# A change to a kernel

A Trainium2 kernel in Tile. Each change is traced through the code before it is run; then its result is given, and at the end why.

## The inputs

From the reference program:

~~~python
D_MODEL = 2048
BATCH = 1
SEQ = 256
DEPTH = 1
ATTN_WIDTH = D_MODEL // 2
CONV_WIDTH = D_MODEL - ATTN_WIDTH
HEAD_DIM = 128
N_HEADS = ATTN_WIDTH // HEAD_DIM
IN_COLS = 3 * ATTN_WIDTH + 2 * CONV_WIDTH
BLOCK = 256
TOP_BLOCKS = 3
Q_CHUNK = 16
CONV_K = 31
N_BUCKETS = 32
MAX_DISTANCE = 128
N_GROUPS = 4
EXPERTS_PER_GROUP = 8
N_EXPERTS = N_GROUPS * EXPERTS_PER_GROUP
EXPERT_TOP_K = 2
D_EXPERT = 256
PLE_DIM = 256
ALPHA = (2 * DEPTH) ** 0.25
BETA = (8 * DEPTH) ** -0.25
LN_EPS = 1e-5
kernel_name = "hymba_moba_conformer_hmoe_deepnorm"
_drawn_inputs = setup_inputs
def setup_inputs(seed: int = 0) -> dict:
    key = jax.random.key(seed)
    ks = jax.random.split(key, 24)
    f32 = jnp.float32
    nrm = lambda k, shape, s: jax.random.normal(k, shape, f32) * s
    return {
        "x": nrm(ks[0], (BATCH, SEQ, D_MODEL), 1.0),
        "p": nrm(ks[1], (DEPTH, BATCH, SEQ, PLE_DIM), 1.0),
        "w_in": nrm(ks[2], (DEPTH, D_MODEL, IN_COLS), D_MODEL ** -0.5),
        "conv_w": nrm(ks[3], (DEPTH, CONV_K, CONV_WIDTH), CONV_K ** -0.5),
        "conv_b": nrm(ks[4], (DEPTH, CONV_WIDTH), 0.02),
        "conv_ln_g": 1.0 + nrm(ks[5], (DEPTH, CONV_WIDTH), 0.02),
        "conv_ln_b": nrm(ks[6], (DEPTH, CONV_WIDTH), 0.02),
        "w_out": nrm(ks[7], (DEPTH, ATTN_WIDTH + CONV_WIDTH, D_MODEL), BETA * D_MODEL ** -0.5),
        "rel_bias": nrm(ks[8], (N_BUCKETS, N_HEADS), 0.5),
        "ln1_g": 1.0 + nrm(ks[9], (DEPTH, D_MODEL), 0.02),
        "ln1_b": nrm(ks[10], (DEPTH, D_MODEL), 0.02),
        "router_g_w": nrm(ks[11], (DEPTH, D_MODEL, N_GROUPS), D_MODEL ** -0.5),
        "router_g_b": nrm(ks[12], (DEPTH, N_GROUPS), 0.01),
        "router_e_w": nrm(ks[13], (DEPTH, D_MODEL, N_EXPERTS), D_MODEL ** -0.5),
        "router_e_b": nrm(ks[14], (DEPTH, N_EXPERTS), 0.01),
        "expert_w_gu": nrm(ks[15], (DEPTH, N_EXPERTS, D_MODEL, 2 * D_EXPERT), D_MODEL ** -0.5),
        "expert_w_down": nrm(ks[16], (DEPTH, N_EXPERTS, D_EXPERT, D_MODEL), BETA * D_EXPERT ** -0.5),
        "ln2_g": 1.0 + nrm(ks[17], (DEPTH, D_MODEL), 0.02),
        "ln2_b": nrm(ks[18], (DEPTH, D_MODEL), 0.02),
        "ple_w": nrm(ks[19], (DEPTH, PLE_DIM, D_MODEL), 0.5 * PLE_DIM ** -0.5),
        "ple_gate_w": nrm(ks[20], (DEPTH, D_MODEL, D_MODEL), D_MODEL ** -0.5),
    }
def setup_inputs(seed=0):
    import zlib
    import numpy as np
    out = dict(_drawn_inputs(seed))
    spreads = {}
    factors = {'conv_b': 3.532,
     'conv_ln_g': 6.003,
     'conv_ln_b': 5.896,
     'router_g_b': 6.491,
     'router_e_b': 5.383,
     'ln2_g': 2.909,
     'ln2_b': 2.928}
    for name, (base, spread) in spreads.items():
        noise = np.random.default_rng([zlib.crc32(name.encode()), seed]).standard_normal(out[name].shape)
        drawn = base * np.exp(spread * noise) if base else spread * noise
        out[name] = __import__('jax').numpy.asarray(drawn.astype(out[name].dtype))
    for name, factor in factors.items():
        out[name] = (out[name] * factor).astype(out[name].dtype)
    return out
~~~

## The kernel

This version passes the check below. Parts that the changes do not touch are left out, as marked.

~~~python
from contextlib import ExitStack, contextmanager
from itertools import product
import numpy as np
import concourse.bass as bass
import concourse.tile as tile
from concourse import mybir
from concourse._compat import with_exitstack
F32 = mybir.dt.float32
F32R = mybir.dt.float32r
I32 = mybir.dt.int32
AF = mybir.ActivationFunctionType
ALU = mybir.AluOpType
AX = mybir.AxisListType
SP = mybir.EngineType.SP
P = 128
T = 256
NT = 2
D = 2048
KT = D // P
NH = 8
CT = 8
CONV_K = 31
NE = 32
EPG = 8
NG = 4
CH = 512
NCH = D // CH
NB = 32
EPS = 1e-5
ALPHA = 2.0 ** 0.25
SCALE = P ** -0.5
RING = 7
RESIDENT = 0
AHEAD = 0
PAIRS = (((15, 32), (3, 128), "resident"), ((7, 64), (9, 64), 0), ((19, 32), (4, 128), 1),
         ((11, 64), (13, 64), None), ((23, 32), (5, 128), 2), ((27, 32), (6, 128), None))
W1 = 5
AFF_LATE = 300
WOUT = ((0, (0, 1)), (1, (0, 1)), (2, (0, 1)), (0, (2, 3)), (1, (2, 3)), (2, (2, 3)), (3, (0, 1, 2, 3)))
TAPS = 1.6
STEPS = 2.5
XS = 1
DENSE_EVERY = 4
FIRST_EVERY = 2
GS = (2, 2)
XTB = 8
TMB = 3
OSB = 4
WARM = (0, 20)
SCB = 3
UB = 6
PTB = 1
WSB = 3
def _t5_bucket(n):
    n = np.maximum(n, 0)
    me = NB // 2
    nf = np.maximum(n, me).astype(np.float32)
    large = me + (np.log(nf / np.float32(me)) / np.log(128 / me) * (NB - me)).astype(np.int32)
    large = np.minimum(large, NB - 1)
    return np.where(n < me, n, large)
def _constants():
    cols, where = [], {}
    def put(name, a):
        full = np.zeros((P, a.shape[1]), np.float32)
        full[: a.shape[0]] = a
        where[name] = (sum(c.shape[1] for c in cols), a.shape[1])
        cols.append(full)
    p = np.arange(P)
    put("ident", np.eye(P))
    put("ones", np.ones((P, P)))
    put("tri", (p[:, None] < p[None, :]).astype(np.float32))
    put("st64", (p[:, None] % 64 == np.arange(64)[None]).astype(np.float32))
    put("st32", (p[:, None] % 32 == np.arange(32)[None]).astype(np.float32))
    put("iota1", np.tile(1 + np.arange(P), (P, 1)))
    put("descg", np.tile(NG - np.arange(NG), (P, 1)))
    put("desce", np.tile(NE - np.arange(NE), (P, 1)))
    e = np.arange(NE)
    put("desce1", np.tile(NE - e + 64, (P, 1)))
    put("kmul", np.full((P, NE), NE))
    put("kneg", np.full((P, NE), -NE))
    last = (e == RESIDENT).astype(np.float32) * 1e5
    put("kdiff", (e + last)[:, None] - (e + last)[None])
    put("iota0", np.tile(e, (NE, 1)))
    put("ecol", e[:, None])
# ... lines 85 to 90 left out
    put("bucket", oh)
    return np.concatenate(cols, 1).astype(np.float32), where
_CONST, _CW = _constants()
_CE = _CW["avg"][0]
_SMALLS = (("convw", CT * CONV_K), ("convb", CT), ("clng", CT), ("clnb", CT), ("relb", NH),
           ("rw", KT * 36), ("rb", 36), ("g1c", KT), ("b1c", KT), ("g2c", KT), ("b2c", KT), ("pT", 2 * T))
_SW, _o = {}, 0
for _n, _s in _SMALLS:
    _SW[_n] = (_o, _s)
    _o += _s
_SN = _o
_SE = _SW["rw"][0]
_RN = _SW["pT"][0] - _SE
@with_exitstack
def tile_trunk(ctx, tc, xT, x, smalls, consts, win_m, win_v, wout, lnrows,
               gu, dn, plew, wgate, out):
    nc = tc.nc
    PE, ACT, DVE, POOL = nc.tensor, nc.scalar, nc.vector, nc.gpsimd
    @contextmanager
    def later(off):
        p = tc.cur_priority
        tc.cur_priority = p + off
        yield
        tc.cur_priority = p
    base = ctx.enter_context(tc.tile_pool(name="base", bufs=1))
    ringp = ctx.enter_context(tc.tile_pool(name="ring", bufs=RING))
    ps = ctx.enter_context(tc.tile_pool(name="ps", bufs=1, space=bass.MemoryType.PSUM))
    dram = ctx.enter_context(tc.tile_pool(name="dram", bufs=1, space=bass.MemoryType.DRAM))
    wsp = ctx.enter_context(tc.tile_pool(name="ws", bufs=WSB))
    rp = ctx.enter_context(tc.tile_pool(name="rp", bufs=1, side="right"))
    NC1 = _CE
    cst = base.tile([P, NC1], F32, name="cst")
    z = [base.tile([P, D], F32, name=f"z{t}") for t in range(NT)]
    epsc = base.tile([P, 1], F32, name="epsc")
    DVE.memset(epsc, EPS)
    stA, stB, stS, stH = (ExitStack() for _ in range(4))
    mp = ctx.enter_context(tc.tile_pool(name="mp", bufs=1, side="right"))
    ap = stA.enter_context(tc.tile_pool(name="ap", bufs=1))
    cst2 = ap.tile([P, _CONST.shape[1] - NC1], F32, name="cst2")
    sml = ap.tile([P, _SE], F32, name="sml")
    def C(name):
        o, n = _CW[name]
        return cst[:, o:o + n] if o < NC1 else cst2[:, o - NC1:o - NC1 + n]
    def S_(name):
        o, n = _SW[name]
        return sml[:, o:o + n]
    def pst(shape, name, tag):
        return ps.tile(shape, F32, tag=tag, bufs={"g": 4, "d": 2, "x": 2}[tag], name=name)
    def load(src, name, into=None):
        t = into or ringp.tile([P, D], F32, tag="ring", name=name)
        nc.sync.dma_start(t, src)
        return t
    def split(src, h, l):
        ACT.copy(h, src)
        return DVE.tensor_tensor(l, src, h.bitcast(F32), op=ALU.subtract)
    taps = []
    due, turn = [0.0], [0]
    rate = [TAPS]
    def step():
        turn[0] = 1 - turn[0]
        i = turn[0] if len(taps) > 1 else 0
        if next(taps[i], taps) is taps:
            taps.pop(i)
    def fill(ins):
        due[0] = min(due[0] + rate[0], 4 * rate[0]) if taps else 0.0
        with tc.issue_after(ins.ins):
            while taps and due[0] >= 1.0:
                due[0] -= 1.0
                step()
    def wsplit(src, name, parts=None):
        h, l = parts or (wsp.tile([P, CH], F32R, tag=f"w{i}", name=f"{name}{i}") for i in "hl")
        fill(split(src, h, l))
        return h, l
    @contextmanager
    def in_order():
# ... lines 166 to 170 left out
        for i in traced[start:]:
            if i.engine in (PE.engine, ACT.engine, DVE.engine):
                if i.engine in prev:
                    tc.add_manual_dep(
# ... lines 175 to 178 left out
    def tok(t):
        return slice(t * P, (t + 1) * P)
    def mm_tok(outs, xh_, xl_, wh, wl, first, last):
        for t, o in enumerate(outs):
            PE.matmul(o, xh_(t), wh, start=first, stop=False)
            PE.matmul(o, xl_(t), wh, start=False, stop=False)
        for t, o in enumerate(outs):
            PE.matmul(o, xh_(t), wl, start=False, stop=last)
    def mm_last(outs, xh_, xl_, items):
        for t, o in enumerate(outs):
            for i, (kt, wh, wl) in enumerate(items):
                PE.matmul(o, xh_(kt, t), wh, start=False, stop=False)
                PE.matmul(o, xl_(kt, t), wh, start=False, stop=False)
                PE.matmul(o, xh_(kt, t), wl, start=False, stop=i == len(items) - 1)
    def warm(n, name):
        if n:
            o = pst([P, CH], f"warm{name}", "x")
            for _ in range(n):
                PE.matmul(o[:, :P], C("ident"), C("ident"), start=True, stop=True)
# ... lines 198 to 210 left out
    wa0 = ringp.tile([P, D], F32, tag="ring", name="wa0")
    wg0 = ringp.tile([P, D], F32, tag="ring", name="wg0")
    xstage = [ringp.tile([P, D], F32, tag="ring", name=f"xT{i}") for i in range(2)]
# ... lines 214 to 218 left out
    xh = [ap.tile([P, 8, T], F32R, name=f"xh{i}") for i in range(2)]
    xl = [ap.tile([P, 8, T], F32R, name=f"xl{i}") for i in range(2)]
    def x_split(q):
        i = q // 2
        for k in range(q % 2 * 4, q % 2 * 4 + 4, XS):
            ks = slice(k, k + XS)
            split(xstage[i].rearrange("p (k t) -> p k t", k=8)[:, ks], xh[i][:, ks], xl[i][:, ks])
    def X(kt):
        return xh[kt // 8][:, kt % 8], xl[kt // 8][:, kt % 8]
    def halves(name):
        return [[mp.tile([P, 2, T], F32R, tag=f"{i}{p}", name=f"{name}{i}{p}") for p in range(KT // 2)] for i in "hl"]
    mixes = halves("mix")
    mixh, mixl = ([m[i // 2][:, i % 2] for i in range(KT)] for m in mixes)
    def quarter(o, w, hf, name, before=None):
        wh, wl = wsplit(w[:, hf * CH:(hf + 1) * CH], f"ws{name}{hf}")
        if before:
            before(hf)
        for k in range(4):
            kt = hf * 4 + k
            a, b = X(kt)
            PE.matmul(o, wh[:, k * P:(k + 1) * P], a, start=kt == 0, stop=False)
            PE.matmul(o, wh[:, k * P:(k + 1) * P], b, start=False, stop=False)
        for k in range(4):
            kt = hf * 4 + k
            PE.matmul(o, wl[:, k * P:(k + 1) * P], X(kt)[0], start=False, stop=kt == KT - 1)
    def projT(m, name, between=(), w=None):
        w = w or load(win_m[m], f"w{name}")
        o = pst([P, CH], f"p{name}", "g")[:, :T]
        for hf in range(4):
            quarter(o, w, hf, name)
            if hf < len(between):
                between[hf]()
        return o
    biasn = ap.tile([P, NH, T], F32, name="biasn")
    def position_bias():
        relm = ap.tile([NB + 1, NH], F32, name="relm")
# ... lines 255 to 258 left out
        wsb = ap.tile([NH, 384], F32, name="wsb")
        ACT.copy(wsb, wps[:NH, :384])
        wdr = dram.tile([NH, P, 384], F32, name="wdr")
# ... lines 262 to 266 left out
    yall = ap.tile([P, CT, T], F32, tag="yall", name="yall")
    cw = S_("convw").rearrange("p (c k) -> p c k", c=CT)
    ysum = ap.tile([P, T], F32, name="ysum")
    def running(total, each, c):
        if c == 1:
            yield DVE.tensor_tensor(total, each[0], each[1], op=ALU.add)
        elif c > 1:
            yield DVE.tensor_tensor(total, total, each[c], op=ALU.add)
    for c in range(CT):
# ... lines 276 to 285 left out
        u = ap.tile([P, ypad + T], F32, tag="u", bufs=UB, name=f"u{c}")
        sg = ap.tile([P, T], F32, tag="sg", bufs=2, name=f"sg{c}")
# ... lines 288 to 292 left out
        def convolve(c, u, y):
            for k in range(1, CONV_K):
                yield DVE.scalar_tensor_tensor(y, u[:, k:k + T], cw[:, c, k:k + 1], y, op0=ALU.mult, op1=ALU.add)
            yield from running(ysum, [yall[:, i] for i in range(CT)], c)
# ... lines 297 to 302 left out
    v = [ap.tile([P, NH * P], F32, name=f"v{t}") for t in range(NT)]
    for c in range(2):
        o = [pst([P, CH], f"pv{c}{t}", "g") for t in range(NT)]
        for g in range(4):
            w = load(win_v[c, g], f"wv{c}{g}")
            for k in range(4):
                kt = g * 4 + k
                wh, wl = wsplit(w[:, k * CH:(k + 1) * CH], f"wsv{c}{kt}")
                a, b = X(kt)
                mm_tok(o, lambda t: a[:, tok(t)], lambda t: b[:, tok(t)], wh, wl, kt == 0, kt == KT - 1)
        for t in range(NT):
            ACT.copy(v[t][:, c * CH:(c + 1) * CH], o[t])
    def conv_norm():
        mean = pst([P, CH], "cmean", "x")[:, :T]
        PE.matmul(mean, C("avg"), ysum, start=True, stop=True)
        sq = [ap.tile([P, ypad + T], F32, tag="u", bufs=UB, name=f"sq{c}")[:, :T] for c in range(CT)]
# ... lines 319 to 324 left out
        crs = ap.tile([P, T], F32, name="crs")
        ctmp = ap.tile([P, T], F32, name="ctmp")
        with tc.issue_after(last_exp[0].ins):
            rstd_of(cvar, crs, ctmp, None)
        yield
        for c in range(CT):
            yield DVE.tensor_tensor(yall[:, c], yall[:, c], crs, op=ALU.mult)
            cs = ap.tile([P, T], F32, tag="sg", bufs=2, name=f"cs{c}")
            with tc.issue_after(last_exp[0].ins):
                last_swish[:] = [
                    ACT.activation(cs, yall[:, c], AF.Silu, bias=S_("clnb")[:, c:c + 1], scale=S_("clng")[:, c:c + 1])]
            yield split(cs, mixh[NH + c], mixl[NH + c])
    last_exp = []
    class Head:
        def __init__(self, h):
            self.h = h
        def scores(self):
# ... lines 342 to 345 left out
            pr = ap.tile([P, 3 * P], F32, tag="pr", bufs=2, name=f"pr{h}")
            DVE.scalar_tensor_tensor(pr[:, 0:P], s[:, 0:P], SCALE, biasn[:, h, P:T], op0=ALU.mult, op1=ALU.add)
            DVE.scalar_tensor_tensor(pr[:, P:], s[:, P:P + T], SCALE, biasn[:, h], op0=ALU.mult, op1=ALU.add)
            nm = ap.tile([P, 2], F32, tag="nm", bufs=2, name=f"nm{h}")
            DVE.tensor_reduce(nm[:, 0:1], pr[:, 0:P], axis=AX.X, op=ALU.max, negate=True)
            DVE.tensor_reduce(nm[:, 1:2], pr[:, P:], axis=AX.X, op=ALU.max, negate=True)
            sm = ap.tile([P, 2], F32, tag="sm", bufs=2, name=f"sm{h}")
            ACT.activation(pr[:, 0:P], pr[:, 0:P], AF.Exp, bias=nm[:, 0:1], accum_out=sm[:, 0:1])
# ... lines 354 to 358 left out
        def turn(self):
            h = self.h
            tp = pst([P, CH], f"tp{h}", "x")
            for i in range(3):
                PE.transpose(tp[:, i * P:(i + 1) * P], self.pr[:, i * P:(i + 1) * P], C("ident"))
            self.pt = ap.tile([P, 3 * P], F32, tag="pt", bufs=PTB, name=f"pt{h}")
            ACT.copy(self.pt, tp[:, :3 * P])
        def values(self):
            h = self.h
            av = pst([P, CH], f"av{h}", "d")[:, :T]
            hs = slice(h * P, (h + 1) * P)
            PE.matmul(av, v[0][:, hs], self.pt[:, 0:T], start=True, stop=False)
            PE.matmul(av[:, P:], v[1][:, hs], self.pt[:, T:], start=False, stop=True)
            split(av, mixh[h], mixl[h])
    prev = None
    for h in range(NH):
# ... lines 375 to 380 left out
        hd.kT = ap.tile([P, T], F32, tag="kT", bufs=2, name=f"kT{h}")
        ACT.copy(hd.kT, pk)
        pq = projT(h, f"q{h}", between=(prev.values,) if prev else ())
        hd.qT = ap.tile([P, T], F32, tag="qT", bufs=2, name=f"qT{h}")
# ... lines 385 to 390 left out
    def after(first, then):
        for g in first:
            yield from g
        yield from then
    taps[:] = [after(list(taps), conv_norm())]
    rate[0] = STEPS
    def drain():
        while taps:
            step()
    dum = rp.tile([P, 1], F32, name="dum")
    def stats(zt, st, c):
        DVE.bn_stats(st[:, c], zt[:, c * CH:(c + 1) * CH])
    def R_(name):
        o, n = _SW[name]
        return rw[:, o - _SE:o - _SE + n]
    def router_setup():
        nc.sync.dma_start(rw, smalls[:, _SE:_SE + _RN])
        for i, rows in enumerate((lng, lnb)):
            for c in range(NCH):
                nc.sync.dma_start(rows[c], lnrows[i:i + 1, c * CH:(c + 1) * CH].to_broadcast([P, CH]))
                scaled = ACT.mul(rows[c], rows[c], ALPHA)
        with tc.issue_after(scaled.ins):
            ACT.activation(dum, epsc, AF.Sqrt)
        rw3 = R_("rw").rearrange("p (k n) -> p k n", k=KT)
        gW = rw3
        bW = sp.tile([P, NT, 2, 192], F32, tag="S", bufs=1, name="bW")
        bW = bW.rearrange("p a b c -> p (a b c)")[:, :KT * 36].rearrange("p (k n) -> p k n", k=KT)
        DVE.tensor_tensor(bW, rw3, R_("b1c").unsqueeze(2).to_broadcast([P, KT, 36]), op=ALU.mult)
        DVE.tensor_tensor(gW, rw3, R_("g1c").unsqueeze(2).to_broadcast([P, KT, 36]), op=ALU.mult)
        gbs = bp.tile([P, 2, 36], F32, name="gbs")
        DVE.tensor_reduce(gbs[:, 0], gW.rearrange("p k n -> p n k"), axis=AX.X, op=ALU.add)
# ... lines 422 to 426 left out
        gb = bp.tile([P, 2, 36], F32, name="gb")
        ACT.copy(gb, gbp)
        return gW, gb
    outs, kept, held = {}, [], []
    for c, gs in WOUT:
        if c not in outs:
            outs[c] = [pst([P, CH], f"po{c}{t}", "d" if c == 2 else "g") for t in range(NT)]
        for g in gs:
# ... lines 435 to 437 left out
            for k in range(4):
                kt = g * 4 + k
                wh, wl = wsplit(w[:, k * CH:(k + 1) * CH], f"wso{c}{kt}")
                if c == 3 and kt >= KT - WSB:
                    held.append((kt, wh, wl))
                else:
                    mm_tok(outs[c], lambda t: mixh[kt][:, tok(t)], lambda t: mixl[kt][:, tok(t)], wh, wl,
                           kt == 0, kt == KT - 1)
        if held:
            mm_last(outs[c], lambda kt, t: mixh[kt][:, tok(t)], lambda kt, t: mixl[kt][:, tok(t)], held)
        if gs[-1] < 3:
            continue
        if c == 0:
            stA.close()
            sp = stS.enter_context(tc.tile_pool(name="sp", bufs=1))
            bp = stB.enter_context(tc.tile_pool(name="bp", bufs=1))
            rw = bp.tile([P, _RN], F32, name="rw")
            lng = [sp.tile([P, CH], F32, tag="Yh", bufs=4, name=f"lng{c}") for c in range(NCH)]
            lnb = [sp.tile([P, CH], F32, tag="Yl", bufs=4, name=f"lnb{c}") for c in range(NCH)]
            st1 = [bp.tile([P, NCH, 6], F32, name=f"st1{t}") for t in range(NT)]
            gW, gb = router_setup()
            hhp = stH.enter_context(tc.tile_pool(name="hhp", bufs=1, side="right"))
# ... lines 460 to 463 left out
        zT = [sp.tile([P, 2, T], F32, tag="XT", bufs=XTB, name=f"zT{c}{j}") for j in range(2)]
# ... lines 465 to 475 left out
        for t, (c, zT), k in product(range(NT), kept, range(4)):
            kt = c * 4 + k
            PE.matmul(lgp[t], zT[k // 2][:, k % 2, tok(t)], gW[:, kt], start=kt == 0, stop=kt == KT - 1)
        kept = []
    def norm_stats(sts, pool, name):
        mv = pool.tile([P, NT, 2], F32, name=f"mv{name}")
        for t in range(NT):
            DVE.bn_aggr(mv[:, t], sts[t])
        r = pool.tile([P, NT], F32, name=f"r{name}")
        tmp = pool.tile([P, NT], F32, name=f"rt{name}")
        rstd_of(mv[:, :, 1], r, tmp, NT)
        nmr = pool.tile([P, NT], F32, name=f"nmr{name}")
        DVE.scalar_tensor_tensor(nmr, mv[:, :, 0], -1.0, r, op0=ALU.mult, op1=ALU.mult)
        return [(mv[:, t, 0:1], r[:, t:t + 1], nmr[:, t:t + 1]) for t in range(NT)]
    hTh, hTl = halves("hT")
    gbc = rp.tile([P, 4, KT], F32, name="gbc")
    for i, n in enumerate(("g1c", "b1c", "g2c", "b2c")):
        DVE.tensor_copy(gbc[:, i], R_(n))
    def hT(a, kt):
        return lambda t: a[kt // 2][:, kt % 2, tok(t)]
    def first_norm(c):
        cs = slice(c * CH, (c + 1) * CH)
        for t in range(NT):
            ACT.activation(z[t][:, cs], z[t][:, cs], AF.Identity, bias=mvr[t][2], scale=mvr[t][1])
    def turned(c, norm):
        tps_ = []
        for j in range(2):
            tp = pst([P, 2, T], f"tr{norm}{c}{j}", "x")
            for k in range(2):
                kt = c * 4 + j * 2 + k
                for t in range(NT):
                    PE.transpose(tp[:, k, t * P:(t + 1) * P], z[t][:, kt * P:(kt + 1) * P], C("ident"))
            tps_.append(tp)
        return tps_
    def hidden(c, tps_, pool, tag, bufs, norm):
        tmps = []
        for j, tp in enumerate(tps_):
            tmp = pool.tile([P, 2, T], F32, tag=tag, bufs=bufs, name=f"tm{norm}{c}{j}")
            for k in range(2):
                kt = c * 4 + j * 2 + k
                g_, b_ = (gbc[:, 2 * norm + i, kt:kt + 1] for i in range(2))
                if j:
                    DVE.tensor_scalar(tmp[:, k], tp[:, k], g_, b_, op0=ALU.mult, op1=ALU.add)
                else:
                    ACT.activation(tmp[:, k], tp[:, k], AF.Identity, bias=b_, scale=g_)
            tmps.append(tmp)
        yield
        for j, tmp in enumerate(tmps):
            kt = c * 4 + j * 2
            split(tmp, hTh[kt // 2], hTl[kt // 2])
    hz = []
    def first_split(c):
        hz.append(hhp.tile([P, 2, NT, CH], F32R, tag="hh", bufs=4, name=f"hz{c}"))
        for t in range(NT):
            split(z[t][:, c * CH:(c + 1) * CH], hz[c][:, 0, t], hz[c][:, 1, t])
    def first_affine(c):
        cs = slice(c * CH, (c + 1) * CH)
        for t in range(NT):
            DVE.tensor_tensor(z[t][:, cs], z[t][:, cs], lng[c], op=ALU.mult)
            DVE.tensor_tensor(z[t][:, cs], z[t][:, cs], lnb[c], op=ALU.add)
    order = rp.tile([1, NE], I32, name="order")
    comb = rp.tile([P, NT, NE], F32, name="comb")
    def sources(src):
        kind, i = src
        if kind == "static":
            gs = [gu[i, g] for g in range(4)]
            ds_ = [dn[i, k] for k in range(2)]
        else:
            e = nc.values_load(order[0:1, i:i + 1], engines=[SP], min_val=0, max_val=NE - 1,
                               skip_runtime_bounds_check_because="an expert's index from a permutation")
            gs = [gu[bass.ds(e, 1), g].rearrange("o p f -> (o p) f") for g in range(4)]
            ds_ = [dn[bass.ds(e, 1), k].rearrange("o p f -> (o p) f") for k in range(2)]
        return f"{kind[0]}{i}", gs, ds_
    def down_at(k, n):
        o = k * 1024 + n % 2 * CH
        return slice(o, o + CH)
    last_silu = []
    def activate(nat, w, name):
        at = rp.tile([P, T], F32, tag="at", bufs=2, name=f"at{name}")
        last_silu[:] = [ACT.activation(at, nat[:, :T], AF.Silu)]
        DVE.scalar_tensor_tensor(at, at, w, nat[:, T:], op0=ALU.mult, op1=ALU.mult)
        return at
    class Dense:
        def __init__(self, src, cw_):
            self.cw_ = cw_
            self.name, self.gs, self.ds_ = sources(src)
            self.gp, self.ws = {}, {}
            self.at = 0
        def fetch(self, g, into=None):
            self.gp[g] = load(self.gs[g], f"gu{self.name}{g}", into)
        def fetch_down(self):
            self.dp = [load(self.ds_[k], f"dn{self.name}{k}") for k in range(2)]
        def prep(self, kt, parts=None):
            if kt // 4 not in self.gp:
                self.fetch(kt // 4)
            k = kt % 4
            self.ws[kt] = wsplit(self.gp[kt // 4][:, k * CH:(k + 1) * CH], f"wsg{self.name}{kt}", parts)
        def prep_high(self, kt):
            h, l = (wsp.tile([P, CH], F32R, tag=f"w{i}", name=f"wsg{self.name}{kt}{i}") for i in "hl")
            ACT.copy(h, self.gp[kt // 4][:, kt % 4 * CH:(kt % 4 + 1) * CH])
            self.ws[kt] = h, l
        def prep_low(self, kt):
            h, l = self.ws[kt]
            DVE.tensor_tensor(l, self.gp[kt // 4][:, kt % 4 * CH:(kt % 4 + 1) * CH], h.bitcast(F32), op=ALU.subtract)
        def mm(self, kt):
            if kt == 0:
                self.F = [pst([P, CH], f"F{self.name}_{t}", "g") for t in range(NT)]
            wh, wl = self.ws.pop(kt)
            mm_tok(self.F, hT(hTh, kt), hT(hTl, kt), wh, wl,
                   kt == 0, kt == KT - 1)
            self.at = kt + 1
        def first_half(self):
            while self.at < KT:
                kt = self.at
                if kt not in self.ws:
                    self.prep(kt)
                self.mm(kt)
                if self.at % 4 == 0:
                    yield
        def steps(self):
            yield from self.first_half()
            yield from self.down()
        def down(self):
            name = self.name
            ah = rp.tile([P, 2, T], F32R, tag="dah", name=f"dah{name}")
            al = rp.tile([P, 2, T], F32R, tag="dal", name=f"dal{name}")
            for t in range(NT):
                at = activate(self.F[t], self.cw_(t), f"{name}{t}")
                tp = pst([P, 2, P], f"dtp{name}{t}", "x")
                for k in range(2):
                    PE.transpose(tp[:, k], at[:, k * P:(k + 1) * P], C("ident"))
                split(tp, ah[:, :, t * P:(t + 1) * P], al[:, :, t * P:(t + 1) * P])
            if not hasattr(self, "dp"):
                self.fetch_down()
            dp = self.dp
            for n in range(NCH):
                cs = slice(n * CH, (n + 1) * CH)
                o = [pst([P, CH], f"do{name}{n}{t}", "g") for t in range(NT)]
                for k in range(2):
                    wh, wl = wsplit(dp[n // 2][:, down_at(k, n)], f"wsd{name}{n}{k}")
                    mm_tok(o, lambda t: ah[:, k, tok(t)], lambda t: al[:, k, tok(t)], wh, wl, k == 0, k == 1)
                for t in range(NT):
                    DVE.tensor_tensor(z[t][:, cs], z[t][:, cs], o[t], op=ALU.add)
                if n == 1:
                    yield
            yield
    resident = Dense(("static", RESIDENT), lambda t: comb[:, t, RESIDENT:RESIDENT + 1])
    for g in range(4):
        resident.fetch(g, hhp.tile([P, D], F32, tag="hh", bufs=4, name=f"pre{g}"))
    resident.prep(0, [bp.tile([P, CH], F32R, name=f"early{i}") for i in "hl"])
    if AHEAD:
        resident.fetch_down()
    def rt(name, n):
        return bp.tile([P, NT, n], F32, name=name)
    lg = rt("lg", 36)
    perm = bp.tile([NE, NE], F32, name="perm")
    sc = rp.tile([P, 2, NT, NE], F32, name="sc")
    poss = sc[:, 0]
    combs = sc[:, 1]
    def selection():
        G_ = lg[:, :, 0:NG]
        E_ = lg[:, :, NG:]
# ... lines 638 to 642 left out
        gm, gq, gmq, gmask = rt("gm", 1), rt("gq", NG), rt("gmq", 1), rt("gmask", NG)
        DVE.tensor_reduce(gm, G_, axis=AX.X, op=ALU.max)
        ngm = rt("ngm", 1)
        DVE.tensor_scalar(ngm, gm, -1.0, None, op0=ALU.mult)
        for t in range(NT):
            DVE.scalar_tensor_tensor(gq[:, t], G_[:, t], gm[:, t], C("descg"), op0=ALU.is_equal, op1=ALU.mult)
        DVE.tensor_reduce(gmq, gq, axis=AX.X, op=ALU.max)
        for t in range(NT):
            DVE.tensor_scalar(gmask[:, t], gq[:, t], gmq[:, t], -1e30, op0=ALU.is_lt, op1=ALU.mult)
# ... lines 652 to 657 left out
        for t in range(NT):
            DVE.max(mx[:, t], el[:, t])
        for t in range(NT):
            DVE.scalar_tensor_tensor(ka[:, t], el[:, t], mx[:, t, 0:1], C("desce1"), op0=ALU.is_equal, op1=ALU.mult)
            DVE.scalar_tensor_tensor(kb[:, t], el[:, t], mx[:, t, 1:2], C("desce"), op0=ALU.is_equal, op1=ALU.mult)
        DVE.tensor_tensor(ka, ka, kb, op=ALU.add)
        for t in range(NT):
            DVE.max(kx[:, t], ka[:, t])
        for t in range(NT):
            DVE.tensor_scalar(Aas[:, t], ka[:, t], kx[:, t, 1:2], None, op0=ALU.is_ge)
        pg_, rr, gd = rt("pg_", 1), rt("rr", 1), rt("gd", NG)
        def exponentials():
            for t in range(NT):
                ACT.activation(gd[:, t], G_[:, t], AF.Exp, bias=ngm[:, t], accum_out=pg_[:, t])
            for t in range(NT):
                ACT.activation(rr[:, t], mx[:, t, 0:1], AF.Exp, bias=mx[:, t, 1:2], scale=-1.0)
        picked.extend((exponentials, pg_, rr, ka, kx, Aas))
        yield
        D_ = pst([P, CH], "cnt", "d")[:NE, :NE]
# ... lines 677 to 682 left out
        kgt = bp.tile([NE, NE], F32, name="kgt")
        DVE.tensor_scalar(kgt, D_, 0.0, None, op0=ALU.is_gt)
        rank = bp.tile([NE, 1], F32, name="rank")
# ... lines 686 to 691 left out
    def places(pg_, rr, ka, kx, Aas):
        den, c1, c2 = (rt(n, 1) for n in ("den", "c1", "c2"))
        pm, cmb2 = rt("pm", NE), rt("cmb2", NE)
        pos = pst([P, NT, NE], "pos", "x")
        PE.matmul(pos[:, 0], C("tri"), Aas[:, 0], start=True, stop=True)
        PE.matmul(pos[:, 1], C("ones"), Aas[:, 0], start=True, stop=False)
        PE.matmul(pos[:, 1], C("tri"), Aas[:, 1], start=False, stop=True)
        DVE.scalar_tensor_tensor(den, rr, 1.0, pg_, op0=ALU.add, op1=ALU.mult)
        DVE.reciprocal(c1, den)
        DVE.tensor_tensor(c2, c1, rr, op=ALU.mult)
        DVE.scalar_tensor_tensor(pm, pos, 1.0, Aas, op0=ALU.add, op1=ALU.mult)
        for t in range(NT):
            DVE.tensor_scalar(comb[:, t], ka[:, t], kx[:, t, 0:1], c1[:, t], op0=ALU.is_equal, op1=ALU.mult)
            DVE.tensor_scalar(cmb2[:, t], ka[:, t], kx[:, t, 1:2], c2[:, t], op0=ALU.is_equal, op1=ALU.mult)
        DVE.tensor_tensor(comb, comb, cmb2, op=ALU.add)
        yield
        tps = pst([P, CH], "tps", "d")
        for t in range(NT):
            PE.transpose(tps[:NE, t * P:(t + 1) * P], pm[:, t], C("ident"))
            PE.transpose(tps[:NE, T + t * P:T + (t + 1) * P], comb[:, t], C("ident"))
        yield
        tsb = bp.tile([NE, 2 * T], F32, name="tsb")
        ACT.copy(tsb, tps[:NE])
        yield
        srt = pst([P, 2, NT, NE], "srt", "d")
        for i in range(2):
            for t in range(NT):
                PE.matmul(srt[:, i, t], tsb[:, i * T + t * P:i * T + (t + 1) * P], perm, start=True, stop=True)
        DVE.tensor_copy(sc, srt)
        yield
    def gather_steps(blocks, name, info, XT):
        S = sp.tile([P, NT, 2, 192], F32R, tag="S", bufs=1, name=f"S{name}")
        for b, (r0, M) in enumerate(blocks):
            G = P // M
            W = P + 64 if G == 4 else P
            io = C("iota1")[:, :M].unsqueeze(1).to_broadcast([P, G, M])
            Sw = sp.tile([P, NT, P], F32, tag="Sw", name=f"Sw{name}{b}")
            for t in range(NT):
                DVE.tensor_tensor(
                    S[:, t, b, :P].rearrange("p (g m) -> p g m", g=G), io,
                    poss[:, t, r0:r0 + G].unsqueeze(2).to_broadcast([P, G, M]), op=ALU.is_equal)
                if G == 4:
                    DVE.tensor_copy(S[:, t, b, P:W], S[:, t, b, :W - P].bitcast(F32))
                DVE.tensor_tensor(
                    Sw[:, t].rearrange("p (g m) -> p g m", g=G),
                    S[:, t, b, :P].bitcast(F32).rearrange("p (g m) -> p g m", g=G),
                    combs[:, t, r0:r0 + G].unsqueeze(2).to_broadcast([P, G, M]), op=ALU.mult)
            wp = pst([P, 2], f"wp{name}{b}", "x")
            for t in range(NT):
                PE.matmul(wp[:, 0:1], Sw[:, t], C("ones")[:, 0:1], start=t == 0, stop=t == 1)
            w = sp.tile([P, 1], F32, tag="w", bufs=4, name=f"w{name}{b}")
            ACT.copy(w, wp[:, 0:1])
            info.append((r0, M, w, S, f"{name}{b}"))
        yield
        for q in range(8):
            xp = pst([P, 2, T], f"xp{name}{q}", "x")
            for k in range(2):
                kt = q * 2 + k
                i = 0
                o_ = kt % 4 * P
                for t in range(NT):
                    for part in range(2):
                        PE.matmul(xp[:, k].rearrange("p (b s) -> p b s", b=2), hz[kt // 4][:, part, t, o_:o_ + P],
                                  S[:, t, :, :P], start=i == 0, stop=i == 3)
                        i += 1
            xs = sp.tile([P, 2, T], F32, tag="XT", bufs=XTB, name=f"XT{name}{q}")
            kt = 2 * q
            ACT.activation(xs[:, 0], xp[:, 0], AF.Identity, bias=gbc[:, 1, kt:kt + 1], scale=gbc[:, 0, kt:kt + 1])
            kt += 1
            DVE.tensor_scalar(xs[:, 1], xp[:, 1], gbc[:, 0, kt:kt + 1], gbc[:, 1, kt:kt + 1],
                              op0=ALU.mult, op1=ALU.add)
            XT.append(xs)
            yield
    def normed_half(c, j):
        cs = slice(c * CH + j * 256, c * CH + (j + 1) * 256)
        for t in range(NT):
            ACT.activation(z[t][:, cs], z[t][:, cs], AF.Identity, bias=mvr[t][2], scale=mvr[t][1])
    def turn_half(c, j):
        tp = pst([P, 2, T], f"tr0{c}{j}", "x")
        for k, t in product(range(2), range(NT)):
            kt = c * 4 + j * 2 + k
            PE.transpose(tp[:, k, tok(t)], z[t][:, kt * P:(kt + 1) * P], C("ident"))
        return tp
    def scaled_half(c, j, tp, eng):
        tmp = sp.tile([P, 2, T], F32, tag="XT", bufs=XTB, name=f"tm0{c}{j}")
        for k in range(2):
            kt = c * 4 + j * 2 + k
            g_, b_ = (gbc[:, i, kt:kt + 1] for i in range(2))
            if eng[k] == "v":
                DVE.tensor_scalar(tmp[:, k], tp[:, k], g_, b_, op0=ALU.mult, op1=ALU.add)
            else:
                ACT.activation(tmp[:, k], tp[:, k], AF.Identity, bias=b_, scale=g_)
        return tmp
    def high_half(c, j, tmp):
        ACT.copy(hTh[2 * c + j], tmp)
    def low_half(c, j, tmp):
        DVE.tensor_tensor(hTl[2 * c + j], tmp, hTh[2 * c + j].bitcast(F32), op=ALU.subtract)
    picked = []
    with in_order():
        resident.prep_high(1)
        mvr = norm_stats(st1, bp, "n1")
        warm(W1, "r1")
        sel = selection()
        normed_half(0, 0)
        tp0 = turn_half(0, 0)
        normed_half(0, 1)
        tp1 = turn_half(0, 1)
        tm0 = scaled_half(0, 0, tp0, "aa")
        high_half(0, 0, tm0)
        next(sel)
        exponentials, *picked = picked
        exponentials()
        next(sel)
        low_half(0, 0, tm0)
        resident.mm(0)
        tm1 = scaled_half(0, 1, tp1, "aa")
        high_half(0, 1, tm1)
        next(sel)
        resident.prep_low(1)
        resident.mm(1)
        pl_ = places(*picked)
        next(pl_)
        low_half(0, 1, tm1)
        first_norm(1)
        next(pl_)
        next(pl_)
        resident.prep(2)
        next(pl_)
        first = [], []
        gs_ = gather_steps(PAIRS[0][:2], "p0", *first)
        next(gs_)
        tpn = {}
        for kt in range(2, KT + 2):
            c, k = kt // 4, kt % 4
            if kt < KT:
                if kt + 1 < KT:
                    resident.prep(kt + 1)
                resident.mm(kt)
            if k == 0 and c:
                next(gs_)
            if kt in (2, 4):
                first_norm(2 + c)
            if k == 1 and c:
                next(gs_)
            if k == 2 and c + 1 < NCH:
                tps_ = [turn_half(c + 1, j) for j in range(2)]
                tms_ = [scaled_half(c + 1, j, tps_[j], "av") for j in range(2)]
                for j in range(2):
                    high_half(c + 1, j, tms_[j])
                    low_half(c + 1, j, tms_[j])
            if k == 2 and c < NCH:
                first_split(c)
    stB.close()
    stC = ExitStack()
    cp = stC.enter_context(tc.tile_pool(name="cp", bufs=1))
    def settled():
        for c in range(NCH):
            first_affine(c)
            if c % 2:
                yield
        yield from resident.down()
    sums = {}
    def block(info, XT, b, before_down=None, done=None):
        r0, M, w, S, name = info
        G = P // M
        st = {128: None, 64: "st64", 32: "st32"}[M]
        srcs = [sources(("rank", r0 + e)) for e in range(G)]
        folds = []
        for e in range(G):
            _, gs, _ = srcs[e]
            s0 = b * P + e * M
            pg = pst([P, CH], f"pg{name}{e}", "g")
            for g in range(4):
                gp = load(gs[g], f"gu{name}{e}{g}")
                for k in range(4):
                    kt = g * 4 + k
                    j = kt % G
                    PE.matmul(pg[j * M:(j + 1) * M], XT[kt // 2][:, kt % 2, s0:s0 + M],
                              gp[:, k * CH:(k + 1) * CH],
                              start=kt < G, stop=kt >= KT - G, tile_position=(0, j * M) if G > 1 else None)
                yield
            if G > 1:
                pgs = cp.tile([P, CH], F32, tag="pgs", bufs=4, name=f"pgs{name}{e}")
                ACT.copy(pgs, pg)
                folds.append(pgs)
        if G > 1:
            nat = pst([P, CH], f"nat{name}", "g")
            for e in range(G):
                PE.matmul(nat[e * M:(e + 1) * M], C(st), folds[e], start=True, stop=True,
                          tile_position=(0, e * M))
        else:
            nat = pg
        at = activate(nat, w, name)
        tp = pst([P, 2, P], f"atp{name}", "x")
        for k in range(2):
            PE.transpose(tp[:, k], at[:, k * P:(k + 1) * P], C("ident"))
        aT = cp.tile([P, 2, P], F32, tag="aT", bufs=2, name=f"aT{name}")
        DVE.tensor_copy(aT, tp)
        tabs = []
        for n in range(2 if G == 4 else 1):
# ... lines 892 to 894 left out
            sct = cp.tile([P, T], F32R, tag="sct", bufs=SCB, name=f"sct{name}{n}")
# ... lines 896 to 900 left out
        for hf in range(2):
# ... lines 902 to 908 left out
            Yh = {n: sp.tile([P, CH], F32R, tag="Yh", bufs=4, name=f"Yh{name}{n}") for n in ns}
            Yl = {n: sp.tile([P, CH], F32R, tag="Yl", bufs=4, name=f"Yl{name}{n}") for n in ns}
            for e0 in range(0, G, two):
# ... lines 912 to 914 left out
                for e in es:
                    src = srcs[e][2][hf]
                    if final:
                        dp[e] = ringp.tile([P, D], F32, tag="ring", name=f"dn{name}{e}{hf}")
# ... lines 919 to 933 left out
            if closing:
                with in_order():
                    for n in ns:
                        split(dps[n], Yh[n], Yl[n])
                        sct = tabs[n % 2 if G == 4 else 0]
                        for t in range(NT):
# ... lines 940 to 944 left out
                    warm(WARM[1], "n2")
                return
            for n in ns:
                split(dps[n], Yh[n], Yl[n])
            for n in ns:
                for t in range(NT):
                    o = pst([P, CH], f"so{name}{n}{t}", "x")
                    ts_ = slice(t * P, (t + 1) * P)
                    sct = tabs[n % 2 if G == 4 else 0]
                    with tc.issue_after(mmi.ins):
                        PE.matmul(o, sct[:, ts_], Yh[n], start=True, stop=False)
                        PE.matmul(o, sct[:, ts_], Yl[n], start=False, stop=True)
# ... lines 957 to 960 left out
    st2 = [rp.tile([P, NCH, 6], F32, name=f"st2{t}") for t in range(NT)]
    def done(t, c):
        stats(z[t], st2[t], c)
    def dense(side):
        if side == "resident":
            return settled()
        return Dense(("rank", side), lambda t: combs[:, t, side:side + 1]).steps()
    ple = []
    def embedding(pool):
        pT = pool.tile([P, 2, T], F32, name="pT")
        o_ = _SW["pT"][0]
        nc.sync.dma_start(pT, smalls[:, o_:o_ + 2 * T].rearrange("p (k t) -> p k t", k=2))
        pw = [load(plew[k], f"pw{k}") for k in range(2)]
        ple.extend(pool.tile([P, D], F32, name=f"ple{t}") for t in range(NT))
        yield
        for c in range(NCH):
            cs = slice(c * CH, (c + 1) * CH)
            for t in range(NT):
                pl = pst([P, CH], f"pl{c}{t}", "g")
                for k in range(2):
                    PE.matmul(pl, pT[:, k, t * P:(t + 1) * P], pw[k][:, cs], start=k == 0, stop=k == 1)
                ACT.copy(ple[t][:, cs], pl)
            yield
    nxt, coming = [first], [iter(())]
    for i, (b0, b1, side) in enumerate(PAIRS):
        info, XT = nxt[0]
        def ahead():
            if i + 1 < len(PAIRS):
                info, XT = [], []
                nxt[0] = info, XT
                coming[0] = gather_steps(PAIRS[i + 1][:2], f"p{i + 1}", info, XT)
        def gathering(n):
            for _ in range(n):
                next(coming[0], None)
        last = done if i == len(PAIRS) - 1 else None
        if last:
            stH.close()
            gp_ = ctx.enter_context(tc.tile_pool(name="gp", bufs=1, side="right"))
            sd = embedding(gp_)
        s0 = block(info[0], XT, 0, ahead if b0[1] == 32 else None, last if b0[1] == 32 else None)
        s1 = block(info[1], XT, 1, None if b0[1] == 32 else ahead, None if b0[1] == 32 else last)
        if not last:
            sd = dense(side) if side is not None else iter(())
        if b0[1] == 32:
            every = FIRST_EVERY if side == "resident" else DENSE_EVERY
            m = 0
            for n in range(16):
                next(s0)
                m += 1
                for _ in range((n + 1) * 6 // 16 - n * 6 // 16):
                    next(s1)
                    m += 1
                if m >= every:
                    m -= every
                    next(sd, None)
            for _ in s1:
                pass
            for _ in s0:
                gathering(GS[0])
                m += 1
                if m >= every:
                    m -= every
                    next(sd, None)
        else:
            n = 0
            for st_ in (s0, s1):
                for _ in st_:
                    gathering(GS[1])
                    n += 1
                    if n % 4 == 2:
                        next(sd, None)
        for _ in sd:
            pass
        gathering(9)
    stC.close()
    stS.close()
    dp_ = ctx.enter_context(tc.tile_pool(name="dp", bufs=1))
    wgp = {g: load(wgate[0, g], f"wg0{g}") for g in (2, 3, 0, 1)}
    g2 = gp_.tile([P, D], F32, name="g2")
    b2 = dp_.tile([P, D], F32, name="b2")
    nc.sync.dma_start(g2, lnrows[2:3].to_broadcast([P, D]))
    nc.sync.dma_start(b2, lnrows[3:4].to_broadcast([P, D]))
    gates = {}
    def normed(p):
        ps_, n, o_ = slice(p * 256, (p + 1) * 256), p // 2, p % 2 * 256
        src = [sums[t, n][:, o_:o_ + 256] if (t, n) in sums else z[t][:, ps_] for t in range(NT)]
        ACT.activation(z[0][:, ps_], src[0], AF.Identity, bias=mvr[0][2], scale=mvr[0][1])
        DVE.tensor_scalar(z[1][:, ps_], src[1], mvr[1][0], mvr[1][1], op0=ALU.subtract, op1=ALU.mult)
    def turned2(p):
        tp = pst([P, 2, T], f"trH{p}", "x")
        for k, t in product(range(2), range(NT)):
            kt = 2 * p + k
            PE.transpose(tp[:, k, tok(t)], z[t][:, kt * P:(kt + 1) * P], C("ident"))
        return tp
    def hidden2(p, i, tp):
        tmp = dp_.tile([P, 2, T], F32, tag="tmH", bufs=TMB, name=f"tmH{p}")
        for k in range(2):
            kt = 2 * p + k
            g_, b_ = (gbc[:, 2 + j, kt:kt + 1] for j in range(2))
            if i % 2:
                DVE.tensor_scalar(tmp[:, k], tp[:, k], g_, b_, op0=ALU.mult, op1=ALU.add)
            else:
                ACT.activation(tmp[:, k], tp[:, k], AF.Identity, bias=b_, scale=g_)
        split(tmp, hTh[p], hTl[p])
    def gate_high(kt):
        h, l = (wsp.tile([P, CH], F32R, tag=f"w{i}", name=f"wse0{kt}{i}") for i in "hl")
        ACT.copy(h, wgp[kt // 4][:, kt % 4 * CH:(kt % 4 + 1) * CH])
        gates[kt] = h, l
    def gate_prep(kt):
        if kt not in gates:
            gate_high(kt)
        h, l = gates[kt]
        DVE.tensor_tensor(l, wgp[kt // 4][:, kt % 4 * CH:(kt % 4 + 1) * CH], h.bitcast(F32), op=ALU.subtract)
    def gate_mm(kt):
        wh, wl = gates.pop(kt)
        mm_tok(o, hT(hTh, kt), hT(hTl, kt), wh, wl, kt == order2[0], kt == order2[-1])
    with tc.issue_after(last_silu[0].ins):
        ACT.activation(dum, epsc, AF.Sqrt)
    o = [pst([P, CH], f"pe0{t}", "d") for t in range(NT)]
    pairs = (4, 5, 6, 7, 0, 1, 2, 3)
    order2 = [2 * p + k for p in pairs for k in range(2)]
    NP = len(pairs)
    with in_order():
        for kt in order2[:3]:
# ... lines 1085 to 1089 left out
        gate_prep(kt0)
        tps_ = []
        for k in range(2):
            tp = pst([P, T], f"trF{k}", "x")
            for t in range(NT):
                PE.transpose(tp[:, tok(t)], z[t][:, (kt0 + k) * P:(kt0 + k + 1) * P], C("ident"))
            tps_.append(tp)
        tmp = dp_.tile([P, 2, T], F32, tag="tmH", bufs=TMB, name="tmHF")
        ga, ba, gb_, bb = (gbc[:, 2 + j, kt0 + k:kt0 + k + 1] for k in range(2) for j in range(2))
        ACT.activation(tmp[:, 0], tps_[0], AF.Identity, bias=ba, scale=ga)
        DVE.tensor_scalar(tmp[:, 1], tps_[1], gb_, bb, op0=ALU.mult, op1=ALU.add)
        for k in range(2):
            split(tmp[:, k], hTh[kt0 // 2][:, k], hTl[kt0 // 2][:, k])
        gate_prep(order2[1])
        normed(pairs[2])
# ... lines 1105 to 1121 left out
    def affine(c):
        cs = slice(c * CH, (c + 1) * CH)
        for rows, op in ((g2, ALU.mult), (b2, ALU.add)):
            for t in range(NT):
                yield DVE.tensor_tensor(z[t][:, cs], z[t][:, cs], rows[:, cs], op=op)
    def gated(c, o, n):
        for t in range(NT):
            for h in range(n):
                w = CH // n
                cs, os = slice(c * CH + h * w, c * CH + (h + 1) * w), slice(h * w, (h + 1) * w)
                sg = dp_.tile([P, w], F32, tag=f"osg{n}", bufs=OSB, name=f"osg{c}{t}{h}")
                ACT.activation(sg, o[t][:, os], AF.Sigmoid)
                yield DVE.tensor_tensor(sg, sg, ple[t][:, cs], op=ALU.mult)
                yield DVE.tensor_tensor(sg, sg, z[t][:, cs], op=ALU.add)
                nc.sync.dma_start(out[t * P:(t + 1) * P, cs], sg)
    rate[0] = 1.0
    taps.append(affine(0))
    for c in range(1, NCH):
        taps += [affine(c), gated(c - 1, o, 1)]
        o = [pst([P, CH], f"pe{c}{t}", "g") for t in range(NT)]
        held = []
        for kt in range(KT):
            if kt % 4 == 0:
                w = load(wgate[c, kt // 4], f"wg{c}{kt // 4}")
            k = kt % 4
            wh, wl = wsplit(w[:, k * CH:(k + 1) * CH], f"wse{c}{kt}")
            if c == NCH - 1 and kt >= KT - WSB:
                held.append((kt, wh, wl))
            else:
                mm_tok(o, hT(hTh, kt), hT(hTl, kt), wh, wl, kt == 0, kt == KT - 1)
        drain()
    mm_last(o, lambda kt, t: hT(hTh, kt)(t), lambda kt, t: hT(hTl, kt)(t), held)
    for _ in gated(NCH - 1, o, 2):
        pass
def _layout(i):
# ... lines 1157 to 1164 left out
    def put(name, v):
        o, n = _SW[name]
        sm[:v.shape[0], o:o + n] = v.reshape(v.shape[0], n)
# ... lines 1168 to 1171 left out
    rw = np.concatenate([a["router_g_w"][0], a["router_e_w"][0]], 1)
    put("rw", rw.reshape(KT, P, 36).transpose(1, 0, 2))
    put("rb", np.concatenate([a["router_g_b"][0], a["router_e_b"][0]])[None])
    put("g1c", a["ln1_g"][0].reshape(KT, P).T)
    put("b1c", a["ln1_b"][0].reshape(KT, P).T)
    put("g2c", a["ln2_g"][0].reshape(KT, P).T)
    put("b2c", a["ln2_b"][0].reshape(KT, P).T)
    put("relb", a["rel_bias"])
    put("pT", a["p"][0, 0].T.reshape(2, P, T).transpose(1, 0, 2))
    d["smalls"] = sm
    d["consts"] = _CONST
    d["win_m"] = f(w.reshape(KT, P, 40, P).transpose(2, 1, 0, 3).reshape(40, P, D))
    def chunks(m, nc_):
        return f(m.reshape(4, 4, P, nc_, CH).transpose(3, 0, 2, 1, 4).reshape(nc_, 4, P, D))
    d["win_v"] = chunks(w[:, 2048:3072], 2)
    d["wout"] = chunks(a["w_out"][0], NCH)
# ... lines 1188 to 1191 left out
    d["wgate"] = chunks(a["ple_gate_w"][0], NCH)
    return d
def kernel(**inputs):
    import concourse.bacc as _bacc
# ... lines 1196 to 1199 left out
    for name, a in _layout(inputs).items():
        arrays[f"in_{name}_dram"] = a
        args.append(nc.dram_tensor(f"in_{name}_dram", a.shape, mybir.dt.from_np(a.dtype), kind="ExternalInput").ap())
    o = nc.dram_tensor("out_0_dram", (T, D), F32, kind="ExternalOutput").ap()
    with _tile.TileContext(nc) as tc:
        tile_trunk(tc, *args, o)
    r = _run(nc, [arrays], core_ids=[0])
    return r.results[0]["out_0_dram"].reshape(1, T, D)
~~~

## The check

Each version is built for the chip and then run in the instruction-level simulator with its race detector on. The run must end, and the outputs must be finite and agree with the reference within bounds. A version can fail by a data race, a semaphore race, a deadlock, NaN or inf, wrong values, a read of memory that it has not written, or a refusal by the build. The simulator fills memory that was never written with NaN and refuses most reads of bytes that still belong to an earlier tile. Tile gives a tile its slot at its first write; tiles of one tag take their slots in the order in which the code first writes them, while other ready work may be reordered; a deadlock over slots is found when the kernel is built.

## Change 1, to the kernel above

~~~diff
--- before.py
+++ after.py
@@ -35,6 +35,7 @@
 PAIRS = (((15, 32), (3, 128), "resident"), ((7, 64), (9, 64), 0), ((19, 32), (4, 128), 1),
          ((11, 64), (13, 64), None), ((23, 32), (5, 128), 2), ((27, 32), (6, 128), None))
 W1 = 5
+LATE = 8
 AFF_LATE = 300
 WOUT = ((0, (0, 1)), (1, (0, 1)), (2, (0, 1)), (0, (2, 3)), (1, (2, 3)), (2, (2, 3)), (3, (0, 1, 2, 3)))
 TAPS = 1.6
@@ -527,7 +528,8 @@
     def first_split(c):
         hz.append(hhp.tile([P, 2, NT, CH], F32R, tag="hh", bufs=4, name=f"hz{c}"))
         for t in range(NT):
-            split(z[t][:, c * CH:(c + 1) * CH], hz[c][:, 0, t], hz[c][:, 1, t])
+            last = split(z[t][:, c * CH:(c + 1) * CH], hz[c][:, 0, t], hz[c][:, 1, t])
+        return last
     def first_affine(c):
         cs = slice(c * CH, (c + 1) * CH)
         for t in range(NT):
@@ -808,20 +810,30 @@
         high_half(0, 1, tm1)
         next(sel)
         resident.prep_low(1)
+        low_half(0, 1, tm1)
+        first_norm(1)
         resident.mm(1)
         pl_ = places(*picked)
         next(pl_)
-        low_half(0, 1, tm1)
-        first_norm(1)
+        resident.prep(2)
         next(pl_)
+        resident.mm(2)
         next(pl_)
-        resident.prep(2)
+        resident.prep(3)
+        tps_ = [turn_half(1, j) for j in range(2)]
         next(pl_)
         first = [], []
         gs_ = gather_steps(PAIRS[0][:2], "p0", *first)
+        resident.mm(3)
         next(gs_)
-        tpn = {}
-        for kt in range(2, KT + 2):
+        tms_ = [scaled_half(1, j, tps_[j], "av") for j in range(2)]
+        first_split(0)
+        for j in range(2):
+            high_half(1, j, tms_[j])
+            low_half(1, j, tms_[j])
+        first_norm(2)
+        resident.prep(4)
+        for kt in range(4, KT + 2):
             c, k = kt // 4, kt % 4
             if kt < KT:
                 if kt + 1 < KT:
@@ -829,8 +841,8 @@
                 resident.mm(kt)
             if k == 0 and c:
                 next(gs_)
-            if kt in (2, 4):
-                first_norm(2 + c)
+            if kt == 4:
+                first_norm(3)
             if k == 1 and c:
                 next(gs_)
             if k == 2 and c + 1 < NCH:
@@ -840,13 +852,14 @@
                     high_half(c + 1, j, tms_[j])
                     low_half(c + 1, j, tms_[j])
             if k == 2 and c < NCH:
-                first_split(c)
+                settle = first_split(c)
     stB.close()
     stC = ExitStack()
     cp = stC.enter_context(tc.tile_pool(name="cp", bufs=1))
     def settled():
         for c in range(NCH):
-            first_affine(c)
+            with tc.issue_after(settle.ins):
+                first_affine(c)
             if c % 2:
                 yield
         yield from resident.down()
@@ -1002,12 +1015,15 @@
         if not last:
             sd = dense(side) if side is not None else iter(())
         if b0[1] == 32:
+            late = LATE if side == "resident" else 0
+            def beside(n):
+                return max(n - late, 0) * 6 // (16 - late)
             every = FIRST_EVERY if side == "resident" else DENSE_EVERY
             m = 0
             for n in range(16):
                 next(s0)
                 m += 1
-                for _ in range((n + 1) * 6 // 16 - n * 6 // 16):
+                for _ in range(beside(n + 1) - beside(n)):
                     next(s1)
                     m += 1
                 if m >= every:
~~~

### Trace

1. Hunks in order.
   - `LATE = 8`: a new constant.
   - `first_split`: returns its last split, a DVE instruction. Tag "hh" (4 slots) and `z` are touched as before.
   - `in_order` body: `low_half(0, 1, tm1)` and `first_norm(1)` move ahead of `resident.mm(1)`. Steps 2 and 3 of the resident expert leave the loop and interleave with `places`. `turn_half(1, j)` (two PSUM tiles, tag "x") moves ahead of the last `next(pl_)` and of `next(gs_)`. `scaled_half(1, j, ...)`, `first_split(0)` and the halves of column 1 follow `next(gs_)`. `first_norm(2)` and `prep(4)` come next, and the loop starts at 4.
   - Loop: `first_norm(3)` at `kt == 4`; `settle` keeps the last split.
   - `settled`: `first_affine` runs under `issue_after(settle.ins)`.
   - Pair loop: `beside` moves the s1 steps of the resident pair later.

2. Weight slots: tags "wh" and "wl" have `WSB = 3` slots. `resident.prep(0, ...)` uses its own `early` tiles. `prep_high(1)` takes slot 0, `prep(2)` slot 1, `prep(3)` slot 2. `prep(4)` needs slot 0, last read by `resident.mm(1)`, which is traced earlier. At kt=4, `prep(5)` needs slot 1, freed by `mm(2)`. At kt=14, `prep(15)` takes slot 2 (14 mod 3), freed by `mm(12)`. Each release precedes its need in traced order, so these tags close.

3. Does `first_split(0)` take an "hh" slot too early? `pre0` to `pre3` hold the four slots, and `hz0` follows `pre0`. The last reader of `gp[0]` is `prep(3)`, traced before `first_split(0)`. At kt=6, `hz1` needs `gp[1]`, last read by `prep(7)`, which is traced at the top of that trip. At kt=14, `hz3` needs `gp[3]`, last read by `prep(15)`, again in the same trip. No fault.

4. Generator counts. `places` yields four times and is advanced four times, so `sc` is written by `DVE.tensor_copy(sc, srt)` before `gather_steps` reads `poss` and `combs`. `next(gs_)` is called once, then at kt = 4, 5, 8, 9, 12, 13, 16, 17: nine steps, one setup and eight q. Step q=0 reads `hz[0]`, which `first_split(0)` has written. Column 2 is normalised by `first_norm(2)` before kt=6, and column 3 at kt=4 before kt=10. The values read are written first.

5. PSUM tag "x" has two slots: `bufs={"g": 4, "d": 2, "x": 2}[tag]`. The printed "x" tiles from here, in the order of first writes:
   - `pos`, in the first `next(pl_)`, read by `DVE.scalar_tensor_tensor(pm, pos, ...)` in that same step;
   - `tr010`, from `turn_half(1, 0)`;
   - `tr011`, from `turn_half(1, 1)`;
   - `wpp00` and `wpp01`, from the first `next(gs_)`, whose `yield` stands after the loop over both blocks.

   `places` uses tag "d" for `tps` and `srt`, so nothing else of tag "x" comes between. Once `pos` is released, `tr010` and `tr011` hold both slots.

6. Question: when is a slot freed for `wpp00`? The only readers of `tr010` are in `scaled_half(1, 0, tps_[0], "av")`: `ACT.activation(tmp[:, 0], tp[:, 0], ...)` for k=0 and `DVE.tensor_scalar` for k=1. The readers of `tr011` are the same pair with j=1. The changed code traces all four after `next(gs_)`. The first write of `wpp00` is `PE.matmul(wp[:, 0:1], Sw[:, t], ...)`, so that matmul must wait for the ACT and DVE reads of `tr010`.

7. Could those reads be pulled forward past the gather step? The sequence stands inside `with in_order():`, which walks `traced[start:]` for `PE.engine, ACT.engine, DVE.engine` and calls `tc.add_manual_dep` on each engine's consecutive instructions. Part of its body is left out; the visible test `if i.engine in prev` with that call chains every instruction to its predecessor on the engine. Inside `next(gs_)`, ACT executes `ACT.copy(w, wp[:, 0:1])` for block 0. In ACT's traced order that copy precedes `scaled_half(1, 0)`'s activation.

8. The chain then runs:
   - `ACT.activation` on `tr010` waits, by ACT order, for `ACT.copy(w, wp[:, 0:1])`;
   - that copy waits for the `wpp00` matmuls, which write what it reads;
   - those matmuls wait for a slot of "x", freed only when that same `ACT.activation` has read `tr010`.

   This is a cycle. Taking the slot of `tr011` instead does not open it, as its reader on ACT comes after the copy as well. `wpp01` would meet the same wait. The Trainium skill's page on PSUM gives eight banks per partition, and 4 + 2 + 2 slots use them all, so there is no spare bank for tag "x".

9. Is the arrangement of column 0 a counterexample? `turn_half(0, 0)` and `turn_half(0, 1)` also hold both slots, but the next printed "x" tile is `pos`, and both `scaled_half(0, ...)` calls are traced before it. In the version before the change, `next(gs_)` stood ahead of column 1's turns, so `wpp00` and `wpp01` were read by their own copies before `tr010` was written; every later turn and its scaling sit in one trip with no other "x" tile between. Only the moved turns straddle another user of the tag. The left-out lines of `selection` come before `pos`; they cannot release `tr010`.

10. `settled`: `settle` is bound at kt=14 to the DVE subtract of column 3, before `settled` runs. The affine's in-place write of `z` follows `first_split`'s reads anyway, and the edge is on the same engine, from an earlier instruction. Nothing in it points backwards.

11. `beside` with late=8: `beside(8)` is 0, `beside(9)` is 0, `beside(10)` is 1, `beside(16)` is 8*6//8 = 6. So six s1 steps are taken as before, and the tail loop drains the rest. With late=0 the formula equals the old one. The resident pair starts s1's "g" tile later, after the third `next(sd)` at n=5, when `F` has been read by `activate`, which eases the four "g" slots.

12. Weighing: values, never-written reads and the weight tags all check out. The fault is the slot cycle of steps 5 to 8, which holds on every schedule that honours `in_order`, and it would be met while the kernel is built, before any value exists. The forecast is a deadlock over the PSUM tag "x": `wpp00` waits on `tr010`, whose ACT read is queued behind the copy of `wpp00`.

Verdict before the run: it deadlocks (chance of passing: 3 in 100).

### Result

The version deadlocked.

~~~text
DeadlockException: Deadlock detected!
Tile Sp1_5053 (needed by I-5055, InstTensorTensor from kernel.py::732) is waiting for a slot of tag 'S' of pool 'sp' (bufs=1); all of that tag's slots are held by Sp0_4334.
Tile wpp00_4342 (needed by I-4343, InstMatmult from kernel.py::743) is waiting for a slot of tag 'x' of pool 'ps' (bufs=2); all of that tag's slots are held by tr010_4312, tr011_4317.
Tile Swp01_4347 (needed by I-4349, InstTensorTensor from kernel.py::737) is waiting for a slot of tag 'Sw' of pool 'sp' (bufs=1); all of that tag's slots are held by Swp00_4335.
Tile dns01_4741 (needed by I-4742, InstDMACopy from kernel.py::142) is waiting for a slot of tag 'ring' of pool 'ring' (bufs=7); all of that tag's slots are held by dns00_4739, gup0000_4666, gup0001_4672, gup0002_4686, gup0003_4692, gup0010_4709, gup0011_4715.
If the tiles on a line above must be live at the same time, raise bufs= for their tag or give some of them another tag.
  line 1220, in kernel: with _tile.TileContext(nc) as tc:
~~~

## Trying a fix

Steps 5 to 8 found it: `wpp00_4342`, needed by I-4343, wants tag 'x' (bufs=2), held by `tr010_4312` and `tr011_4317`. The S, Sw and ring lines likely follow from it. Both scalings must be traced before `next(gs_)`; moving them keeps the turns early.

~~~diff
--- before.py
+++ after.py
@@ -826,6 +826,6 @@
         gs_ = gather_steps(PAIRS[0][:2], "p0", *first)
         resident.mm(3)
+        tms_ = [scaled_half(1, j, tps_[j], "av") for j in range(2)]
         next(gs_)
-        tms_ = [scaled_half(1, j, tps_[j], "av") for j in range(2)]
         first_split(0)
         for j in range(2):
~~~

All four reads of `tr010` and `tr011` now precede the gather's matmuls and copies on every chained engine, so both "x" slots come free for `wpp00` and `wpp01`. Tag "XT" receives the same tiles in the same order, and no space total changes. The remaining risk is a second slot fault, hidden by this one, in the left-out lines of `block` under the new `beside` order; the printed counts show none, so passing is likely. Chance of passing: 90 in 100.

The patched version passed the check.

The run confirms that tracing both scalings before `next(gs_)` cures the fault for the check; it was not run on a chip. It gives up the gather's first step ahead of the scalings in ACT and DVE order, and keeps the early turns. "Both scalings must be traced before `next(gs_)`" is too strong: the turns could instead stand after it, as before the change. No run tested `settle` or `beside` alone. No printed line needs the same repair.

## Why change 1 failed

The rule is the message's: a slot is given only once its holder is released; the code's `bufs` and tracing order make it a cycle. Before the change the reads of the gather step's weight tiles were traced before column 1's turns.

DVE closes a second ring, likely from the message: its half of the scaling was traced after the second block's writes to `Sw`, whose one slot stays held until the first block's matmuls have read it. The patched order opens both rings, with "av" kept.

On a chip. The build stops while the instructions are being ordered, so no program exists and nothing reaches a chip.

The trace in hindsight. The forecast of a deadlock was right. Step 8 decided it, and the message agrees with step 6. Recounted and agreeing: four `places` yields, nine gather steps, `beside(10)` = 12 // 8 = 1 and `beside(16)` = 6, and 14 mod 3 = 2 for `prep(15)`. Step 7 rested on the left-out body of `in_order`; the deadlock fits its reading. The trace missed the DVE ring through the single "Sw" slot. The patched version keeps the other edits, `settle`, `beside` and the earlier steps of the resident expert, so the result settles that together they pass the check.

To carry over. When a tile's first write is moved ahead of other users of its tag while its readers stay behind them in a forced engine order, list the next tiles of the tag up to those readers: if one of them can get no slot until the moved tile is read, and that read queues behind work that waits for that slot, the build deadlocks.
